# A change to a kernel

A Trainium2 kernel in raw Bass. Each change is traced through the code before it is run; then its result is given, and at the end why.

## The inputs

From the reference program:

~~~python
D_MODEL = 1024
BATCH = 1
SEQ = 512
DEPTH = 1
CHUNK = 64
N_META = 16
PAD = CHUNK - N_META
A_KDIM = 128
A_HEADS = D_MODEL // A_KDIM
A_FDIM = A_HEADS * A_KDIM
A_WIDTH = D_MODEL // 2
A_VDIM = A_WIDTH // A_HEADS
POOL_WINDOWS = (2, 4, 8, 16)
B_GROUPS = 4
B_WIDTH = D_MODEL // 2
B_GDIM = B_WIDTH // B_GROUPS
N_BRANCH = 2
SPLITS = (A_FDIM, 2 * A_FDIM, 2 * A_FDIM + A_WIDTH, 2 * A_FDIM + 2 * A_WIDTH,
          2 * A_FDIM + 2 * A_WIDTH + B_WIDTH, 2 * A_FDIM + 2 * A_WIDTH + B_WIDTH + D_MODEL)
IN_COLS = 2 * A_FDIM + 2 * A_WIDTH + B_WIDTH + N_BRANCH * D_MODEL
D_FF = ((8 * D_MODEL // 3 + 127) // 128) * 128
CONV_W = 3
EPS = 1e-6
DEPTH_2 = 2
HEAD_DIM = 64
N_Q_HEADS = 12
N_KV_HEADS_A = 4
N_MEM_HEADS = 4
N_MEM = 256
MIX_WIDTH = (N_Q_HEADS + N_MEM_HEADS) * HEAD_DIM
W_IN_A = (N_Q_HEADS + 2 * N_KV_HEADS_A + N_MEM_HEADS) * HEAD_DIM
W_IN_B = (3 * N_Q_HEADS + N_MEM_HEADS) * HEAD_DIM
WINDOW = 128
BLOCK = 128
GRID_W = 64
NA_ROWS_MAX = 8
NA_COLS = 16
def setup_inputs(seed=0):
    out = dict(first_inputs(seed))
    for name, value in second_inputs(seed + 1).items():
        if name != "x":
            out[name + "_2"] = value
    return out
def setup_inputs(seed=0):
    import zlib
    import numpy as np
    out = dict(_drawn_inputs(seed))
    spreads = {}
    factors = {'b_f': 8.0,
     'head_norm_g': 2.733,
     'conv_b': 8.0,
     'norm_mix_2': 6.479,
     'norm_ffn_2': 2.726,
     'norm_mem_2': 8.0,
     'norm_final_2': 2.875,
     'sink_a_2': 4.831}
    for name, (base, spread) in spreads.items():
        noise = np.random.default_rng([zlib.crc32(name.encode()), seed]).standard_normal(out[name].shape)
        drawn = base * np.exp(spread * noise) if base else spread * noise
        out[name] = __import__('jax').numpy.asarray(drawn.astype(out[name].dtype))
    for name, factor in factors.items():
        out[name] = (out[name] * factor).astype(out[name].dtype)
    return out
~~~

## The kernel

This version passes the check below. Parts that the changes do not touch are left out, as marked.

~~~python
from contextlib import ExitStack
import concourse.bass as bass
from concourse import mybir
from concourse.alu_op_type import AluOpType as ALU
ACT = mybir.ActivationFunctionType
AX = mybir.AxisListType
F32 = mybir.dt.float32
F32R = mybir.dt.float32r
U8 = mybir.dt.uint8
P = 128
D = 1024
KD = D // P
SEQ = 512
# ... lines 14 to 16 left out
EPS = 1e-6
# ... lines 18 to 25 left out
FT = DFF // P
FH = FT // 2
HD = 64
QH = 12
KVA = 4
MH = 4
AH = QH + MH
NMEM = 256
# ... lines 34 to 36 left out
SLOT = FH * P
UNIT = KD * P
def columns():
    at, n = {}, 0
# ... lines 41 to 43 left out
        at[name] = n
# ... lines 45 to 48 left out
    at, n = {}, 0
    for name, width in (("ident", P), ("ones", P), ("pair_ones", P), ("restart", T1), ("first_counts", 64),
                        ("eps", 1), ("slopes", QH)):
        at[name] = n
# ... lines 53 to 55 left out
def build(nc, t):
    pc, cc = columns(), constant_columns()
    ctx = ExitStack()
    with ctx:
        def sem(name):
            return ctx.enter_context(nc.semaphore(name))
        fixed = [(nc.sbuf_usable_end - nc.sbuf_bytes_remaining + 31) // 32 * 32]
        def sb(at, name, shape, dt=F32):
# ... lines 64 to 72 left out
        lbc = sb(fixed, "lbc", [P, 5, KD])
        stat = sb(fixed, "stat", [P, 13, 6])
# ... lines 75 to 80 left out
        w_hi = [sb(fixed, f"w_hi{i}", [P, SLOT], F32R) for i in range(2)]
        w_lo = [sb(fixed, f"w_lo{i}", [P, SLOT], F32R) for i in range(2)]
        H = sb(fixed, "H", [P, KD, T1])
        z_hi = sb(fixed, "z_hi", [P, KD, T1], F32R)
        z_lo = sb(fixed, "z_lo", [P, KD, T1], F32R)
        region = fixed[0]
        at = [region]
# ... lines 88 to 95 left out
        at = [first_rows]
# ... lines 97 to 102 left out
        at = [scratch]
        sq = [sb(at, f"sq{i}", [P, T1]) for i in range(2)]
        acc = sb(at, "acc", [P, T1])
        rstd = sb(at, "rstd", [P, T1])
        sig = sb(at, "sig", [P, T1])
# ... lines 108 to 111 left out
        at = [scratch + 5 * 4 * T1]
# ... lines 113 to 115 left out
        at = [region + 2 * HEADS * 4 * T1]
        mix_hi = sb(at, "mix_hi", [P, KD, T1], F32R)
        mix_lo = sb(at, "mix_lo", [P, KD, T1], F32R)
        at = [region]
        g_hi = sb(at, "g_hi", [P, FH, T1], F32R)
        g_lo = sb(at, "g_lo", [P, FH, T1], F32R)
# ... lines 122 to 129 left out
        mz_hi = sb(at, "mz_hi", [P, KD, NMEM], F32R)
        mz_lo = sb(at, "mz_lo", [P, KD, NMEM], F32R)
        ur, vr = cv[0], cv[1]
# ... lines 133 to 135 left out
        at = [scratch + 5 * 4 * T1]
        mk_at = at[0]
        mk = sb(at, "mk", [P, 2 * MH, NMEM])
        mv = sb(at, "mv", [P, 2 * 2, NMEM])
# ... lines 140 to 146 left out
        at = [region]
# ... lines 148 to 155 left out
        att_scale = sig
# ... lines 157 to 162 left out
        at = [fixed[0] - 2 * 4 * KD * T1]
# ... lines 164 to 172 left out
        at = [scratch]
        lf = sb(at, "lf", [P, T1])
        kk = sb(at, "kk", [P, T1])
        A = sb(at, "A", [P, T1])
# ... lines 177 to 189 left out
        B = sb(at, "B", [P, T1])
        ps = [ctx.enter_context(nc.psum_tensor(f"ps{i}", [P, 2, 512], F32)) for i in range(4)]
# ... lines 192 to 196 left out
        ones = con[:, cc["ones"]:cc["ones"] + P]
# ... lines 198 to 200 left out
        def vec(name, i=0):
            return par[:, bass.ds(pc[name] + i, 1)]
# ... lines 203 to 215 left out
        hi_done = sem("hi_done")
        lo_done = sem("lo_done")
        used = sem("used")
        ps_free = [sem(f"ps_free{i}") for i in range(2)]
# ... lines 220 to 237 left out
            def at(self, name, count):
                return self.sems[name], count + self.base[name]
# ... lines 240 to 252 left out
        n2, norm_a0, norm_f0, norm_a1, norm_f1 = rounds("late", late_counts, twice, late_counts,
                                                             {**late_counts, "z": KD}, late_counts)
        norm_a, norm_f = (norm_a0, norm_a1), (norm_f0, norm_f1)
        fin_x = sem("fin_x")
        ffn_counts = {"conv": 6 * FH, "sig": 2 * FH, "si": 2 * FH, "g": 2 * FH, "hi": 2 * FH, "lo": 2 * FH}
        f1, *ffn2 = rounds("ffn", ffn_counts, {**ffn_counts, "conv": 0}, {**ffn_counts, "conv": 0})
# ... lines 259 to 264 stand in the diff
        ATT_START = {"s": 12, "ls": 12, "t": 12, "pa": 1, "pd": 1, "y": 2, "out": 3, "bias": 3}
        atts = rounds("att", att_counts, {**att_counts, "sum": 0, "scaled": 14, "q_hi": 12, "q_lo": 12, "va": 2, "vd": 2}, start=ATT_START)
        last = stage("last", "sq", "acc", "z", "turned", "rows", "add", "sum", "root", "inv", "out_dve", "out_pool", "out_act")
        rpb_loaded = [sem(f"rpb_loaded{i}") for i in range(3)]
# ... lines 269 to 277 stand in the diff
            for half in "ab":
                STREAM += [(f"up{l}_{half}", 2 * FH, UNIT), (f"down{l}_{half}", 8, SLOT)]
        UNITS, WIDTHS = {}, []
        for name, count, width in STREAM:
            UNITS[name] = len(WIDTHS)
            WIDTHS += [width] * count
# ... lines 284 to 290 stand in the diff
            FREED[name] = so_far
            so_far = (so_far[0] + a, so_far[1] + b)
# ... lines 293 to 295 left out
        def psv(tokens, i):
            return ps[i][:, :, 0:HALF] if tokens == T1 else ps[i][:, 0, 0:tokens]
# ... lines 298 to 310 left out
        def first_scale(column, rows=P):
            return stat[0:rows, 5, column:column + 1]
        def turned_memory(k):
# ... lines 314 to 319 stand in the diff
            return (ps[0][:, 0, :], ps[0][:, 1, :], ps[1][:, 0, :])[r][:, 0:4 * HD]
        def v_bank(l, half, c):
# ... lines 322 to 327 left out
        HALF_SEQ, DONE = SEQ // 2, (KD - 1) * P
        def last_bank(m, half=0):
# ... lines 330 to 351 left out
        def h_tile(tokens, k):
            return H[:, k, :] if tokens == T1 else H[:, k, META:]
# ... lines 354 to 365 left out
        def cols(w, c0, kt=KD, k0=0, width=P):
            return w[k0 * P:(k0 + kt) * P, bass.ds(c0, width)].rearrange("(k p) c -> p k c", p=P)
# ... lines 368 to 370 left out
        def _(sp):
# ... lines 372 to 376 left out
            def load(n, s, src, kt=KD, width=P):
                sp.wait_ge(lo_done, n + 1)
                sp.dma_start(raw[s][:, 0:kt * width].rearrange("p (k c) -> p k c", k=kt), src)\
                  .then_inc(w_loaded[s], 16)
# ... lines 381 to 407 left out
            def ffn(tag, w_up, w_down):
                for b, half in enumerate("ab"):
                    if tag == "" and b == 1:
                        sp.wait_ge(used, UNITS["up_a"] + 2)
                        sp.dma_start(mem_rows[:, :, :], t["mem_2"][0].rearrange("(c p) d -> p c d", p=P))\
                          .then_inc(mem_loaded, 16)
                        sp.dma_start(att_con[:, :], t["attention_constants"]).then_inc(att_loaded, 16)
                    with sp.Fori(0, FH) as j:
# ... lines 416 to 433 stand in the diff
                    rows = slice(GRID_R - 1 - rq, 2 * GRID_R - 1 - rq)
                    sp.dma_start(rpb_raw[r][rq * BC:(rq + 1) * BC, :, :],
                                 t["rpb"][bass.ds(h, 1), :, rows, :].rearrange("o c r x -> (o c) r x"))\
                      .then_inc(rpb_loaded[r], 16)
            for l in range(2):
# ... lines 439 to 442 left out
                for i in range(qkw // (2 * P)):
                    if l == 1 and 2 <= i < 5:
                        sp.wait_ge(used, n + 2)
# ... lines 446 to 470 left out
        def _(pool):
# ... lines 472 to 510 left out
            def head(h):
# ... lines 512 to 528 left out
            def ffn_low(s, tokens):
                for b in range(2):
                    def body(j):
                        pool.wait_ge(*s.at("hi", b * FH + j + 1))
                        low(gv[:, 0:tokens], g_hi[:, j, 0:tokens], g_lo[:, j, 0:tokens], s["lo"])
                    with pool.Fori(0, FH) as j:
                        body(j)
# ... lines 536 to 542 stand in the diff
                pool.wait_ge(*s.at("q_lo", (8, 12)[l]))
                def biases(h, g, r):
# ... lines 545 to 577 left out
        def _(act):
            def split_hi(n, s, width=UNIT):
                act.wait_ge(w_loaded[s], (n - s) * 8 + 16)
                act.wait_ge(used, n + 1)
                act.activation(w_hi[s][:, 0:width], raw[s][:, 0:width], ACT.Copy).then_inc(hi_done, 1)
# ... lines 583 to 621 left out
            def late_root(s, tokens):
                n, width = pieces(tokens)
                act.wait_ge(*s.at("inv", 1))
                act.activation(stat[0:width, 1, 0:n], stat[0:width, 0, 0:n], ACT.Sqrt).then_inc(s["root"], 1)
# ... lines 626 to 764 left out
            def residual_squares(name, tokens, sems, g=None, g2=None, order=None):
                n, freed = UNITS[name], FREED[name]
# ... lines 767 to 773 left out
                                act.wait_ge(*sems.at("z_lo", m - 1))
                            act.activation(blocked(z), x, ACT.Identity, scale=g(m)).then_inc(sems["z"], 1)
                            act.wait_ge(*sems.at("z", m + 1))
                            act.activation(hi, z, ACT.Copy).then_inc(sems["z_hi"], 1)
                        elif g:
                            act.activation(hi, x, ACT.Identity, scale=g(m)).then_inc(sems["z_hi"], 1)
                        act.activation(square, x, ACT.Square).then_inc(sems["sq"], 1)
                        if g2:
                            act.activation((ur, vr)[s][:, 0:tokens], x, ACT.Square, scale=g2(m))\
                               .then_inc(sems["sq"], 1)
# ... lines 784 to 802 left out
            def memory_split():
                act.wait_ge(mem_turned, 1)
                for k in range(KD):
                    if k >= 4:
# ... lines 807 to 812 stand in the diff
                    act.wait_ge(last["turned"], m + 1)
                    act.activation(out_rows[:, :, m * P:(m + 1) * P],
                                   last_bank(m).rearrange("p (c f) -> p c f", c=CHUNKS), ACT.Copy)\
                       .then_inc(last["rows"], 1)
                act.preload_act_table_set("sqrt_and_others")
                for m in range(KD - 1):
                    s = m % 2
                    act.wait_ge(ps_free[s], freed[s] + 2 + m // 2)
                    if m >= 2:
                        act.wait_ge(last["acc"], m)
                    act.activation(sq[s][:, 0:SEQ], H[:, m, META:], ACT.Square).then_inc(last["sq"], 1)
# ... lines 824 to 846 left out
            def ffn(tag, tokens, s, norm, own, before=None, between=None, **scales):
                for b, half in enumerate("ab"):
# ... lines 849 to 852 left out
                    def body(j, width, first=False):
# ... lines 854 to 859 left out
                        if tag == "":
                            act.wait_ge(*s.at("conv", 3 * jj + 3))
                            act.activation(sig[:, 0:SEQ], cv[2][:, 0:SEQ], ACT.Sigmoid).then_inc(s["sig"], 1)
                        else:
                            act.wait_ge(ps_free[0], FREED[name][0] + 2 + j)
                            act.activation(sig[:, 0:tokens], ur[:, 0:tokens], ACT.Sigmoid).then_inc(s["sig"], 1)
                        split_hi(n + 2 * j + 3, 1, width)
                        act.wait_ge(*s.at("g", jj + 1))
                        act.activation(g_hi[:, j, 0:tokens], gv[:, 0:tokens], ACT.Copy).then_inc(s["hi"], 1)
# ... lines 869 to 873 left out
                    else:
                        peeled(act, FH, body, UNIT, SLOT)
                    if b and between:
# ... lines 877 to 911 stand in the diff
                def rounded_heads(m):
                    act.wait_ge(*s.at("scaled", m + 1))
# ... lines 914 to 917 left out
                    act.activation(hi, tile, ACT.Copy).then_inc(s["q_hi"], 1)
                for m in range(queries + keys + 2):
# ... lines 920 to 922 left out
                    if m == 0 and l == 1:
                        late_root(norm_a[l], SEQ)
# ... lines 925 to 930 stand in the diff
                    for j in range(2):
                        heads = ps[half][j * HD:(j + 1) * HD, 0:1, :]
# ... lines 933 to 937 left out
                        else:
                            head = 2 * (m - queries - keys) + j
# ... lines 940 to 942 left out
                def values_taken(half, count, width):
                    act.wait_ge(used, n + count * (half + 1) + 2)
# ... lines 945 to 954 left out
                def copy(h, memory, b):
                    _, width = span(memory, b)
# ... lines 957 to 997 left out
        def _(dve):
            def split_lo(n, s, width=UNIT):
                dve.wait_ge(hi_done, n + 1)
                dve.tensor_tensor(w_lo[s][:, 0:width], raw[s][:, 0:width], w_hi[s][:, 0:width].bitcast(F32),
                                  ALU.subtract).then_inc(lo_done, 1)
# ... lines 1003 to 1018 left out
                dve.tensor_tensor(yy, y, y, ALU.mult).then_inc(n1["inv"], 1)
                dve.wait_ge(n1["inv"], done + 3)
                dve.tensor_tensor(f, yy, v, ALU.mult).then_inc(n1["inv"], 1)
                dve.wait_ge(n1["inv"], done + 4)
                dve.tensor_scalar(f, f, -0.5, 1.5, ALU.mult, ALU.add).then_inc(n1["inv"], 1)
                dve.wait_ge(n1["inv"], done + 5)
                dve.tensor_tensor(better, y, f, ALU.mult).then_inc(n1["inv"], 1)
# ... lines 1026 to 1065 left out
                dve.tensor_scalar(v, ps[2][0:width, 0, 0:n], 1.0 / D, EPS, ALU.mult, ALU.add).then_inc(s["inv"], 1)
# ... lines 1067 to 1069 left out
                dve.tensor_tensor(yy, y, y, ALU.mult).then_inc(s["inv"], 1)
                dve.wait_ge(*s.at("inv", 3))
                dve.tensor_tensor(f, yy, v, ALU.mult).then_inc(s["inv"], 1)
                dve.wait_ge(*s.at("inv", 4))
                dve.tensor_scalar(f, f, -0.5, 1.5, ALU.mult, ALU.add).then_inc(s["inv"], 1)
                dve.wait_ge(*s.at("inv", 5))
                dve.tensor_tensor(better, y, f, ALU.mult).then_inc(s["inv"], 1)
                dve.wait_ge(*s.at("wide", 1))
            def late_mean(s, tokens):
                n, width = pieces(tokens)
                dve.wait_ge(*s.at("sum", 1))
                dve.tensor_scalar(stat[0:width, 0, 0:n], ps[2][0:width, 0, 0:n], 1.0 / D, EPS, ALU.mult, ALU.add)\
                   .then_inc(s["inv"], 1)
            def late_inverse(s, tokens, row=0, done=1, roots=1):
                n, width = pieces(tokens)
                v, root, y, yy, f, better = (stat[0:width, row + i, 0:n] for i in range(6))
                dve.wait_ge(*s.at("root", roots))
                dve.reciprocal(y, root).then_inc(s["inv"], 1)
                dve.wait_ge(*s.at("inv", done + 1))
                dve.tensor_tensor(yy, y, y, ALU.mult).then_inc(s["inv"], 1)
                dve.wait_ge(*s.at("inv", done + 2))
                dve.tensor_tensor(f, yy, v, ALU.mult).then_inc(s["inv"], 1)
                dve.wait_ge(*s.at("inv", done + 3))
                dve.tensor_scalar(f, f, -0.5, 1.5, ALU.mult, ALU.add).then_inc(s["inv"], 1)
                dve.wait_ge(*s.at("inv", done + 4))
                dve.tensor_tensor(better, y, f, ALU.mult).then_inc(s["inv"], 1)
# ... lines 1096 to 1104 left out
            def keys(h):
                if h:
                    dve.wait_ge(mx["turn"], 10 * (h - 1) + 2)
                    dve.wait_ge(mx["log_k"], h)
                dve.tensor_scalar(kk[:, :], qf[:, 2 * h + 1, :], lbc[:, 2, h:h + 1], lbc[:, 1, h:h + 1],
                                  ALU.mult, ALU.add).then_inc(mx["k"], 1)
# ... lines 1111 to 1126 left out
            dve.tensor_tensor(lbc[:, 4, :], par[:, pc["final_g"]:pc["final_g"] + KD],
                              par[:, pc["mix_g"]:pc["mix_g"] + KD], ALU.mult).then_inc(lb_step, 1)
# ... lines 1129 to 1293 left out
            def residual(name, tokens, sems, g=None, twice=False, order_in=None, order_out=None):
                n, freed = UNITS[name], FREED[name]
                if sems:
                    dve.memset(acc[:, 0:tokens], 0.0).then_inc(sems["acc"], 1)
                    if twice:
                        dve.memset(sig[:, 0:tokens], 0.0).then_inc(sems["acc"], 1)
                def add(m, s, i):
# ... lines 1301 to 1308 left out
                    dve.wait_ge(*sems.at("sq", done + 1))
                    dve.wait_ge(*sems.at("acc", done + 1 + twice))
                    dve.tensor_tensor(sums[:, 0:tokens], sums[:, 0:tokens], x[:, 0:tokens], ALU.add)\
                       .then_inc(sems["acc"], 1)
# ... lines 1313 to 1319 left out
                            dve.wait_ge(*sems.at("z_hi", m + 1))
                            if order_out:
                                dve.tensor_tensor(lo, (ur, vr)[s][:, 0:tokens], hi, ALU.subtract)\
                                   .then_inc(sems["z_lo"], 1)
                            else:
                                dve.scalar_tensor_tensor(lo, h_tile(tokens, m), g(m), hi, ALU.mult, ALU.subtract)\
                                   .then_inc(sems["z_lo"], 1)
# ... lines 1327 to 1346 left out
            def memory_split():
                for k in range(KD):
# ... lines 1349 to 1354 stand in the diff
                for m in range(KD - 1):
                    s = m % 2
                    dve.wait_ge(used, n + m + 3)
                    dve.tensor_tensor(H[:, m, META:], H[:, m, META:], psv(SEQ, s), ALU.add).then_inc(ps_free[s], 1)
                    dve.wait_ge(last["sq"], m + 1)
                    dve.wait_ge(last["acc"], m + 1)
                    dve.tensor_tensor(acc[:, 0:SEQ], acc[:, 0:SEQ], sq[s][:, 0:SEQ], ALU.add).then_inc(last["acc"], 1)
                    if m < 6:
                        split_lo(n + m + 2, s, SLOT)
                for half in range(2):
                    c, lo = 2 * half, half * HALF_SEQ
                    tile = H[:, KD - 1, META + lo:META + lo + HALF_SEQ]
                    dve.wait_ge(used, n + KD + 2 + half)
                    dve.tensor_tensor(tile, tile, ps[1][:, half, 0:HALF_SEQ], ALU.add).then_inc(last["add"], 1)
                    dve.wait_ge(last["add"], half + 1)
# ... lines 1370 to 1372 left out
                    v, root, y, yy, f, better = (stat[:, i, c:c + 2] for i in range(6))
                    done = 6 * half
                    dve.wait_ge(last["sum"], half + 1)
                    dve.tensor_scalar(v, ps[0][:, 1, c:c + 2], 1.0 / D, EPS, ALU.mult, ALU.add).then_inc(last["inv"], 1)
# ... lines 1377 to 1379 left out
                    dve.tensor_tensor(yy, y, y, ALU.mult).then_inc(last["inv"], 1)
                    dve.wait_ge(last["inv"], done + 3)
                    dve.tensor_tensor(f, yy, v, ALU.mult).then_inc(last["inv"], 1)
                    dve.wait_ge(last["inv"], done + 4)
                    dve.tensor_scalar(f, f, -0.5, 1.5, ALU.mult, ALU.add).then_inc(last["inv"], 1)
                    dve.wait_ge(last["inv"], done + 5)
                    dve.tensor_tensor(better, y, f, ALU.mult).then_inc(last["inv"], 1)
# ... lines 1387 to 1390 left out
            def ffn(tag, tokens, s, norm, own, before=None, between=None, **scales):
                for b, half in enumerate("ab"):
# ... lines 1393 to 1396 left out
                    def body(j, width, first=False):
# ... lines 1398 to 1433 left out
                        dve.wait_ge(ps_free[1], FREED[name][1] + 2 + j)
# ... lines 1435 to 1442 left out
                    else:
                        peeled(dve, FH, body, UNIT, SLOT)
                    if b and between:
# ... lines 1446 to 1490 stand in the diff
                first_key, keys = 6, (2, 6)[l]
                def scaled(m):
                    s_, pair = m % 2, m // 2
                    dve.wait_ge(ps_free[s_], freed[s_] + 2 + pair)
# ... lines 1495 to 1498 left out
                    else:
                        head = 2 * (m - first_key - keys)
# ... lines 1501 to 1503 left out
                def rest_heads(m):
# ... lines 1505 to 1511 left out
                    dve.tensor_tensor(lo, tile, hi.bitcast(F32), ALU.subtract).then_inc(s["q_lo"], 1)
# ... lines 1513 to 1516 left out
                for m in range(2 * pairs):
                    if 1 <= m <= first_key + keys:
                        rest_heads(m - 1)
                    split_lo(n + m + 2, m % 2, WIDTHS[n + m + 2])
# ... lines 1521 to 1526 stand in the diff
                    for c in range(2, 4):
                        x = dve.tensor_scalar(v_tok[:, c, half * width:(half + 1) * width],
# ... lines 1529 to 1548 left out
                def copy(h, memory, b):
                    _, width = span(memory, b)
# ... lines 1551 to 1647 left out
        def _(pe):
            uses = [0, 0]
            def products(s, k, w0, rhs_hi, rhs_lo, outs, first, last):
                rounded(s, k, w0, rhs_hi, rhs_lo, outs, first)
                return rest(s, k, w0, rhs_hi, outs, last)
            def rounded(s, k, w0, rhs_hi, rhs_lo, outs, first):
                for rhs, a in ((rhs_hi, first), (rhs_lo, False)):
                    for out, lo, width in outs:
                        pe.matmul(out, w_hi[s][:, w0 + k * P:w0 + (k + 1) * P], rhs[:, lo:lo + width],
                                  start=a, stop=False)
            def rest(s, k, w0, rhs_hi, outs, last):
                for out, lo, width in outs:
                    x = pe.matmul(out, w_lo[s][:, w0 + k * P:w0 + (k + 1) * P], rhs_hi[:, lo:lo + width],
                                  start=False, stop=last)
                return x
            def outs528(i):
                return [(ps[i][:, b, 0:HALF], b * HALF, HALF) for b in range(2)]
            def gemm(name, tokens, count, hi, lo, kt=KD, tile_ready=None, outs_of=None, after_unit=None, in_unit=None):
                n, freed = UNITS[name], FREED[name]
                def pair(i, tile_ready):
                    for s in range(2):
                        pe.wait_ge(ps_free[s], freed[s] + 1 + i)
                        if outs_of:
                            outs = outs_of(s)
                        else:
                            outs = outs528(s) if tokens == T1 else [(ps[s][:, 0, 0:tokens], 0, tokens)]
                        if tile_ready:
                            pe.wait_ge(lo_done, n + 2 * i + s + 3)
                            for k in range(kt):
                                if s == 0:
                                    tile_ready(k)
                                x = products(s, k, 0, hi[:, k, :], lo[:, k, :], outs, k == 0, k == kt - 1)
                                if in_unit and s == 1 and k == 3:
                                    in_unit()
                        else:
                            pe.wait_ge(hi_done, n + 2 * i + s + 1)
                            for k in range(kt):
                                rounded(s, k, 0, hi[:, k, :], lo[:, k, :], outs, k == 0)
                            pe.wait_ge(lo_done, n + 2 * i + s + 3)
                            for k in range(kt):
                                x = rest(s, k, 0, hi[:, k, :], outs, k == kt - 1)
                        x.then_inc(used, 1)
                        if after_unit and tile_ready and s == 0:
                            after_unit()
                if tile_ready:
                    pair(0, tile_ready)
                    with pe.Fori(0, count - 1) as i:
                        pair(i + 1, None)
                else:
                    with pe.Fori(0, count) as i:
                        pair(i, None)
            def late_tile(s):
                return lambda k: pe.wait_ge(*s.at("z_lo", k + 1))
# ... lines 1701 to 1746 left out
            def norm_spread(s, tokens, row=5, done=6, bank=0):
                n, width = pieces(tokens)
                pe.wait_ge(*s.at("inv", done))
                for c in range(n):
                    b, lo = divmod(c * width, HALF) if tokens == T1 else (bank, c * width)
                    x = pe.matmul(ps[3][:, b, lo:lo + width], stat[0:width, row, c:c + 1].to_broadcast([width, P]),
                                  ident[0:width, 0:width], start=True, stop=True)
                x.then_inc(s["wide"], 1)
# ... lines 1755 to 1932 left out
            x.then_inc(used, 1)
# ... lines 1934 to 1936 left out
            gemm("out", T1, 4, mix_hi, mix_lo, KD, lambda k: pe.wait_ge(brs["lo"], k + 3))
            def ffn(tag, tokens, s, norm, between=None):
                normed = SEQ if tag else T1
                for b, half in enumerate("ab"):
                    if b:
                        gemm(f"up{tag}_{half}", tokens, FH, z_hi, z_lo, KD, None, None if tag else conv_outs)
                    else:
                        gemm(f"up{tag}_{half}", tokens, FH, z_hi, z_lo, KD, late_tile(norm),
                             None if tag else conv_outs, lambda: norm_sum(norm, normed),
# ... lines 1946 to 1952 stand in the diff
                             lambda k: pe.wait_ge(*s.at("lo", 2 + b * FH + k)))
            def last_gemm(tile_ready):
                n, freed = UNITS["down1_b"], FREED["down1_b"]
# ... lines 1956 to 1963 left out
                def sums(half):
                    pe.wait_ge(last["acc"], KD)
                    pe.wait_ge(last["sq"], KD + half)
# ... lines 1967 to 1971 left out
                for m in range(KD - 1):
                    s = m % 2
                    outs = [(ps[s][:, 0, :], 0, SEQ)]
# ... lines 1975 to 1989 left out
                    x.then_inc(used, 1)
                pe.wait_ge(ps_free[1], freed[1] + 4)
                pe.wait_ge(lo_done, n + KD + 2)
                for half in range(2):
                    outs = [(ps[1][:, half, 0:HALF_SEQ], half * HALF_SEQ, HALF_SEQ)]
# ... lines 1995 to 2001 left out
                    for k in range(FH):
                        x = rest(1, k, 0, g_hi[:, k, :], outs, k == FH - 1)
# ... lines 2004 to 2009 stand in the diff
                    for c in range(2):
                        x = pe.transpose(turned_memory(k)[:, c * P:(c + 1) * P], mem_rows[:, c, k * P:(k + 1) * P],
# ... lines 2012 to 2052 stand in the diff
                n, freed, s = UNITS[f"v{l}"], FREED[f"out{l}"], atts[l]
                count, kt, width = ((2, 4, KVA * HD), (4, 2, 384))[l]
                def scores(h, r, n_, b, kv):
                    memory = n_ >= QH
                    _, width = span(memory, b)
                    bank = banks(r + b)[:, 0:width]
# ... lines 2059 to 2094 left out
                def turn(h, r, memory, b):
                    _, width = span(memory, b)
# ... lines 2097 to 2103 left out
                def values(h, r, memory, b, kv, n_):
                    _, width = span(memory, b)
                    if b == 0:
                        pe.wait_ge(*s.at("out", h - 2))
                    pe.wait_ge(*(s.at("pd", h + 1) if b == 3 else s.at("pa", 3 * h + (b + 1))))
                    for j in range(width // P):
                        block = key_block(memory, b, j)
                        if memory:
                            v = mv[:, 2 * l + block, (n_ - QH) * HD:(n_ - QH + 1) * HD]
                        else:
                            v = v_tok[:, block, kv * HD:(kv + 1) * HD]
                        x = pe.matmul(y_bank(r)[:, b * HD:(b + 1) * HD], pts[b % 2][:, j * P:(j + 1) * P], v,
                                      start=j == 0, stop=j == width // P - 1)
                    x.then_inc(s["y"], 1)
# ... lines 2118 to 2226 left out
~~~

## The check

Each version is built for the chip and then run in the instruction-level simulator with its race detector on. The run must end, and the outputs must be finite and agree with the reference within bounds. A version can fail by a data race, a semaphore race, a deadlock, NaN or inf, wrong values, a read of memory that it has not written, or a refusal by the build. The simulator fills memory that was never written with NaN and refuses most reads of bytes that still belong to an earlier tile. The race detector takes semaphore waits and drains, with what follows from them, as order. Queue order serves between TensorE's matmuls and transposes, except in the row-tile case below; on another engine it does not order a compute instruction's write after an earlier compute instruction's read, whatever the distance. It also counts as data races, when nothing orders them, two engines on one PSUM bank and 32-partition quadrant, reads included; two matmuls from different row tiles of one tiling mode into one bank and quadrant; and two Pool instructions in which different Q7 cores both read or both write the same 16 partitions, the cores being counted from each operand's start partition. A wait on an engine's compute instruction covers its earlier compute instructions. Most reads of SBUF or PSUM bytes last written under another tensor's name are refused, padding included.

## Change 1, to the kernel above

~~~diff
--- before.py
+++ after.py
@@ -259,6 +259,7 @@
         masks_ready = sem("masks_ready")
         mem_loaded, mem_step, mem_turned = sem("mem_loaded"), sem("mem_step"), sem("mem_turned")
         mem_hi, mem_lo = sem("mem_hi"), sem("mem_lo")
+        mem_keys, mem_values = sem("mem_keys"), sem("mem_values")
         att_counts = {"zero": 1, "scaled": 10, "q_hi": 8, "q_lo": 8, "va": 1, "vd": 1, "s": 4 * AH, "ls": 4 * AH, "max": 4 * MH, "neg": AH, "exp": 4 * AH, "t": 4 * AH,
                       "pa": 3 * AH, "pd": AH, "y": 4 * AH, "sum": QH, "inv": AH, "out": AH, "bias": QH,
                       "turned": KD, "hi": KD, "lo": KD}
@@ -269,9 +270,11 @@
         att_loaded, out_sent = sem("att_loaded"), sem("out_sent")
         STREAM = [("qf", 16, UNIT), ("v", 4, UNIT), ("pinog", 8, UNIT), ("gates", 16, UNIT), ("branch", 8, UNIT),
                   ("out", 8, UNIT)]
-        for half in "ab":
-            STREAM += [(f"up_{half}", 2 * FH, UNIT), (f"down_{half}", 8, SLOT)]
-        STREAM += [("mem", 8, UNIT)]
+        MERGED = [("down", 0), ("down", 1), ("mem", 0), ("down", 2), ("mem", 1), ("down", 3), ("mem", 2), ("down", 4),
+                  ("mem", 3), ("down", 5), ("mem", 4), ("down", 6), ("down", 7), ("mem", 5), ("mem", 6), ("mem", 7)]
+        STREAM += [("up_a", 2 * FH, UNIT), ("down_a", 8, SLOT), ("up_b", 2 * FH, UNIT)]
+        STREAM += [(("down_b" if u == 0 else f"merged{u}"), 1, SLOT if kind == "down" else UNIT)
+                   for u, (kind, _) in enumerate(MERGED)]
         for l in range(2):
             STREAM += [(f"qk{l}", (10, 14)[l], UNIT), (f"v{l}", (2, 8)[l], (UNIT, 2 * 384)[l]),
                        (f"out{l}", 8, UNIT)]
@@ -284,7 +287,6 @@
         FREED, so_far = {}, (0, 0)
         for name, a, b in ([("qf", 8, 8), ("v", 0, 1), ("pinog", 4, 4), ("gates", 8, 8),
                             ("out", 4, 4)] + [(f"{w}_{h}", c, c) for h in "ab" for w, c in (("up", FH), ("down", 4))]
-                           + [("mem", 4, 2)]
                            + [x for l in range(2) for x in
                               [(f"qk{l}", (5, 7)[l], (5, 7)[l]), (f"out{l}", 4, 4)]
                               + [(f"{w}{l}_{h}", c, c) for h in "ab" for w, c in (("up", FH), ("down", 4))]]):
@@ -314,6 +316,9 @@
             return ps[2 + k % 4 // 2][:, k % 2, k // 4 * NMEM:(k // 4 + 1) * NMEM]
         def ls(r, b):
             return (ls_first[:, b, :], ls_second[b][:, :], ls_third[:, b, :])[r]
+        def memory_bank(m, c=0):
+            i, b = (2, m % 4) if m % 4 < 2 else ((3, 1)[m // 4], c)
+            return ps[i][:, b, 0:NMEM]
         def y_slot(head):
             return chunked(y_heads[:, head // 2 * 2, :], 4)[:, :, head % 2 * HD:(head % 2 + 1) * HD]
         def y_bank(r):
@@ -416,18 +421,26 @@
                         n = UNITS[f"up{tag}_{half}"] + 2 * j
                         load(n, 0, cols(w_up, j * P + b * FH * P))
                         load(n + 1, 1, cols(w_up, j * P + (DFF + b * FH * P)))
+                    if tag == "" and b == 1:
+                        downs_and_memory()
+                        continue
                     with sp.Fori(0, 4) as i:
                         n = UNITS[f"down{tag}_{half}"] + 2 * i
                         load(n, 0, cols(w_down, i * (2 * P), FH, b * FH), FH)
                         load(n + 1, 1, cols(w_down, i * (2 * P) + P, FH, b * FH), FH)
+            def downs_and_memory():
+                w_down = t["w_down"][0]
+                for u, (kind, m) in enumerate(MERGED):
+                    n, s = UNITS["down_b"] + u, (UNITS["down_b"] + u) % 2
+                    if kind == "down":
+                        load(n, s, cols(w_down, m * P, FH, FH), FH)
+                        continue
+                    w = t["w_mem_kv_2"][m // 4]
+                    if m % 4 < 2:
+                        load(n, s, cols(w, m % 4 * P))
+                    else:
+                        load(n, s, cols(w, MH * HD, 4, 4 * (m % 2), MH * HD), 4, MH * HD)
             ffn("", t["w_up"][0], t["w_down"][0])
-            n = UNITS["mem"]
-            for l in range(2):
-                w = t["w_mem_kv_2"][l]
-                for s in range(2):
-                    load(n + 4 * l + s, s, cols(w, s * P))
-                for s in range(2):
-                    load(n + 4 * l + 2 + s, s, cols(w, MH * HD, 4, 4 * s, MH * HD), 4, MH * HD)
             def bias_load(h, r):
                 sp.wait_ge(*atts[1].at("bias", h - 2))
                 for rq in range(GRID_R):
@@ -536,7 +549,7 @@
             ffn_low(f1, SEQ)
             for l in range(2):
                 s = atts[l]
-                pool.wait_ge(used, UNITS[("mem", "qk1")[l]] + 2)
+                pool.wait_ge(used, UNITS[f"qk{l}"] + 2)
                 pool.memset(q_mem[HD:, :, :], 0.0).then_inc(s["zero"], 1)
                 pool.wait_ge(*s.at("zero", 1))
                 pool.wait_ge(att_loaded, 16)
@@ -807,6 +820,33 @@
                         act.wait_ge(mem_lo, k - 3)
                     act.activation(mz_hi[:, k, :], turned_memory(k), ACT.Identity, scale=vec("mem_g", k))\
                        .then_inc(mem_hi, 1)
+            def merged_squares():
+                n, freed, sums = UNITS["down_b"], FREED["down_b"], norm_a0
+                for u, (kind, m) in enumerate(MERGED):
+                    act.wait_ge(used, n + u + 3)
+                    split_hi(n + u + 2, (n + u) % 2, WIDTHS[n + u + 2])
+                    if kind == "down":
+                        i = m % 2
+                        x = h_tile(SEQ, m)
+                        act.wait_ge(ps_free[i], freed[i] + 2 + m // 2)
+                        act.activation(z_hi[:, m, 0:SEQ], x, ACT.Identity, scale=lbc[:, 4, m:m + 1])\
+                           .then_inc(sums["z_hi"], 1)
+                        if m >= 2:
+                            act.wait_ge(*sums.at("acc", 2 * m))
+                        act.activation(sq[i][:, 0:SEQ], x, ACT.Square).then_inc(sums["sq"], 1)
+                        act.activation((ur, vr)[i][:, 0:SEQ], x, ACT.Square, scale=vec("final_g", m))\
+                           .then_inc(sums["sq"], 1)
+                    elif m % 4 < 2:
+                        head = MH * (m // 4) + 2 * (m % 4)
+                        act.activation(mk[:, head, :], memory_bank(m), ACT.Copy)
+                        for j in range(2):
+                            x = act.activation(mk[j * HD:(j + 1) * HD, head + 1, :], memory_bank(m)[HD:, :], ACT.Copy)
+                        x.then_inc(mem_keys, 1)
+                    if m == 5 and kind == "mem":
+                        late_root(sums, SEQ)
+                    elif m == 6 and kind == "mem":
+                        act.wait_ge(*sums.at("inv", 9))
+                        act.activation(stat[:, 7, 0:4], stat[:, 6, 0:4], ACT.Sqrt).then_inc(sums["root"], 1)
             def last_squares():
                 n, freed = UNITS["down1_b"], FREED["down1_b"]
                 def rows(m):
@@ -877,35 +917,12 @@
                         between()
                     if b and not norm:
                         last_squares()
+                    elif b and tag == "":
+                        merged_squares()
                     else:
                         residual_squares(f"down{tag}_{half}", tokens, norm if b else None, **(scales if b else {}))
             ffn("", SEQ, f1, norm_a0, n2, memory_rows, memory_split,
                 g=lambda k: lbc[:, 4, k:k + 1], g2=lambda k: vec("final_g", k))
-            n = UNITS["mem"]
-            def memory_keys(l, t_):
-                act.wait_ge(used, n + 4 * l + t_ + 3)
-                head = MH * l + 2 * t_
-                act.activation(mk[:, head, :], ps[t_][:, 0, 0:NMEM], ACT.Copy)
-                for j in range(2):
-                    x = act.activation(mk[j * HD:(j + 1) * HD, head + 1, :], ps[t_][HD:, 0, 0:NMEM], ACT.Copy)
-                x.then_inc(ps_free[t_], 1)
-            split_hi(n + 2, 0)
-            memory_keys(0, 0)
-            split_hi(n + 3, 1)
-            late_root(norm_a0, SEQ)
-            memory_keys(0, 1)
-            split_hi(n + 4, 0)
-            act.wait_ge(*norm_a0.at("inv", 9))
-            act.activation(stat[:, 7, 0:4], stat[:, 6, 0:4], ACT.Sqrt).then_inc(norm_a0["root"], 1)
-            split_hi(n + 5, 1)
-            memory_keys(1, 0)
-            split_hi(n + 6, 0)
-            memory_keys(1, 1)
-            split_hi(n + 7, 1)
-            act.wait_ge(*norm_a0.at("wide", 2))
-            act.activation(att_scale[:, 0:SEQ], ps[3][:, 1, :], ACT.Copy).then_inc(norm_a0["copied"], 1)
-            split_hi(n + 8, 0)
-            split_hi(n + 9, 1)
             def layer(l):
                 n, freed = UNITS[f"qk{l}"], FREED[f"qk{l}"]
                 queries, keys, s = 6, (2, 6)[l], atts[l]
@@ -925,6 +942,9 @@
                     split_hi(n + m + 2, half, WIDTHS[n + m + 2])
                     if m == 0 and l == 1:
                         late_scale(norm_a[l], SEQ, att_scale)
+                    elif m == 0:
+                        act.wait_ge(*norm_a0.at("wide", 2))
+                        act.activation(att_scale[:, 0:SEQ], ps[3][:, 1, :], ACT.Copy).then_inc(norm_a0["copied"], 1)
                     act.wait_ge(used, n + m + 3)
                     if 2 <= m < queries + keys:
                         act.wait_ge(*s.at("q_lo", m - 1))
@@ -1349,6 +1369,51 @@
                     dve.wait_ge(mem_hi, k + 1)
                     dve.scalar_tensor_tensor(mz_lo[:, k, :], turned_memory(k), vec("mem_g", k),
                                              mz_hi[:, k, :].bitcast(F32), ALU.mult, ALU.subtract).then_inc(mem_lo, 1)
+            def merged_residual():
+                n, freed, s = UNITS["down_b"], FREED["down_b"], norm_a0
+                def chain_one():
+                    late_mean(s, SEQ)
+                    late_inverse(s, SEQ)
+                    dve.wait_ge(*s.at("inv", 6))
+                    dve.tensor_tensor(stat[:, 11, 0:4], stat[:, 5, 0:4], stat[:, 5, 0:4], ALU.mult).then_inc(s["inv"], 1)
+                    dve.wait_ge(*s.at("inv", 7))
+                    dve.tensor_tensor(stat[:, 10, 0:4], stat[:, 11, 0:4], ps[2][:, 0, 4:8], ALU.mult)\
+                       .then_inc(s["inv"], 1)
+                    dve.wait_ge(*s.at("inv", 8))
+                    dve.tensor_scalar(stat[:, 6, 0:4], stat[:, 10, 0:4], 1.0 / D, EPS, ALU.mult, ALU.add)\
+                       .then_inc(s["inv"], 1)
+                def chain_two():
+                    late_inverse(s, SEQ, 6, 9, 2)
+                    dve.wait_ge(*s.at("inv", 14))
+                    dve.tensor_tensor(stat[:, 12, 0:4], stat[:, 11, 0:4], stat[:, 5, 0:4], ALU.mult)\
+                       .then_inc(s["inv"], 1)
+                dve.memset(acc[:, 0:SEQ], 0.0).then_inc(s["acc"], 1)
+                dve.memset(sig[:, 0:SEQ], 0.0).then_inc(s["acc"], 1)
+                for u, (kind, m) in enumerate(MERGED):
+                    i = m % 2
+                    if kind == "down":
+                        dve.wait_ge(used, n + u + 3)
+                        dve.tensor_tensor(h_tile(SEQ, m), h_tile(SEQ, m), psv(SEQ, i), ALU.add).then_inc(ps_free[i], 1)
+                    split_lo(n + u + 2, (n + u) % 2, WIDTHS[n + u + 2])
+                    if kind == "down":
+                        dve.wait_ge(*s.at("z_hi", m + 1))
+                        dve.wait_ge(ps_free[i], freed[i] + 2 + m // 2)
+                        dve.scalar_tensor_tensor(z_lo[:, m, 0:SEQ], h_tile(SEQ, m), lbc[:, 4, m:m + 1],
+                                                 z_hi[:, m, 0:SEQ].bitcast(F32), ALU.mult, ALU.subtract)\
+                           .then_inc(s["z_lo"], 1)
+                        for j, (total, x) in enumerate(((acc, sq[i]), (sig, (ur, vr)[i]))):
+                            dve.wait_ge(*s.at("sq", 2 * m + j + 1))
+                            dve.wait_ge(*s.at("acc", 2 * m + j + 1))
+                            dve.tensor_tensor(total[:, 0:SEQ], total[:, 0:SEQ], x[:, 0:SEQ], ALU.add)\
+                               .then_inc(s["acc"], 1)
+                    elif m % 4 == 3:
+                        dve.wait_ge(used, n + u + 3)
+                        l, bank = m // 4, (3, 1)[m // 4]
+                        dve.tensor_copy(mv[:, 2 * l:2 * l + 2, :], ps[bank][:, :, 0:NMEM]).then_inc(mem_values, 1)
+                    if kind == "mem" and m == 5:
+                        chain_one()
+                    elif kind == "mem" and m == 6:
+                        chain_two()
             def last_residual():
                 n = UNITS["down1_b"]
                 dve.memset(acc[:, 0:SEQ], 0.0).then_inc(last["acc"], 1)
@@ -1446,45 +1511,14 @@
                         between()
                     if b and not norm:
                         last_residual()
+                    elif b and tag == "":
+                        merged_residual()
                     else:
                         residual(f"down{tag}_{half}", tokens, norm if b else None, **(scales if b else {}))
             ffn("", SEQ, f1, norm_a0, n2, memory_rows, memory_split, g=lambda k: lbc[:, 4, k:k + 1], twice=True)
-            n = UNITS["mem"]
-            def memory_values(l):
-                dve.wait_ge(used, n + 4 * l + 6)
-                dve.tensor_copy(mv[:, 2 * l:2 * l + 2, :], ps[0][:, :, 0:NMEM]).then_inc(ps_free[0], 1)
             def final_scaled(k):
                 dve.scalar_tensor_tensor(h_tile(SEQ, k), h_tile(SEQ, k), vec("final_g", k), psv(SEQ, 3),
                                          ALU.mult, ALU.mult).then_inc(fin_x, 1)
-            s = norm_a0
-            split_lo(n + 2, 0)
-            split_lo(n + 3, 1)
-            late_mean(s, SEQ)
-            late_inverse(s, SEQ)
-            dve.wait_ge(*s.at("inv", 6))
-            dve.tensor_tensor(stat[:, 11, 0:4], stat[:, 5, 0:4], stat[:, 5, 0:4], ALU.mult).then_inc(s["inv"], 1)
-            dve.wait_ge(*s.at("inv", 7))
-            dve.tensor_tensor(stat[:, 10, 0:4], stat[:, 11, 0:4], ps[2][:, 0, 4:8], ALU.mult).then_inc(s["inv"], 1)
-            dve.wait_ge(*s.at("inv", 8))
-            dve.tensor_scalar(stat[:, 6, 0:4], stat[:, 10, 0:4], 1.0 / D, EPS, ALU.mult, ALU.add).then_inc(s["inv"], 1)
-            split_lo(n + 4, 0)
-            late_inverse(s, SEQ, 6, 9, 2)
-            dve.wait_ge(*s.at("inv", 14))
-            dve.tensor_tensor(stat[:, 12, 0:4], stat[:, 11, 0:4], stat[:, 5, 0:4], ALU.mult).then_inc(s["inv"], 1)
-            memory_values(0)
-            split_lo(n + 5, 1)
-            dve.wait_ge(*s.at("wide", 1))
-            for k in range(3):
-                final_scaled(k)
-            split_lo(n + 6, 0)
-            for k in range(3, 6):
-                final_scaled(k)
-            split_lo(n + 7, 1)
-            for k in range(6, KD):
-                final_scaled(k)
-            split_lo(n + 8, 0)
-            memory_values(1)
-            split_lo(n + 9, 1)
             def layer(l):
                 s = atts[l]
                 n, freed = UNITS[f"qk{l}"], FREED[f"qk{l}"]
@@ -1521,6 +1555,8 @@
                     if m == 0:
                         dve.wait_ge(*norm_a[l].at("copied", 1))
                     scaled(m)
+                    if l == 0 and m < KD:
+                        final_scaled(m)
                 n = UNITS[f"v{l}"]
                 def values_taken(half, count, width):
                     dve.wait_ge(used, n + count * (half + 1) + 2)
@@ -1946,7 +1982,9 @@
                              lambda: norm_spread(norm, normed))
                     if b and between:
                         between()
-                    if b and tag == "1":
+                    if b and tag == "":
+                        merged_gemm(lambda k: pe.wait_ge(*s.at("lo", 2 + FH + k)))
+                    elif b and tag == "1":
                         last_gemm(lambda k: pe.wait_ge(*s.at("lo", 2 + FH + k)))
                     else:
                         gemm(f"down{tag}_{half}", tokens, 4, g_hi, g_lo, FH,
@@ -2004,6 +2042,66 @@
                     x.then_inc(used, 1)
                 sums(1)
                 turn(KD - 1, 1, 2)
+            def merged_gemm(tile_ready):
+                n, freed = UNITS["down_b"], FREED["down_b"]
+                def down(u, m):
+                    s, i = (n + u) % 2, m % 2
+                    outs = [(ps[i][:, 0, :], 0, SEQ)]
+                    pe.wait_ge(ps_free[i], freed[i] + 1 + m // 2)
+                    if m == 0:
+                        pe.wait_ge(lo_done, n + u + 3)
+                        for k in range(FH):
+                            tile_ready(k)
+                            x = products(s, k, 0, g_hi[:, k, :], g_lo[:, k, :], outs, k == 0, k == FH - 1)
+                        return x
+                    pe.wait_ge(hi_done, n + u + 1)
+                    for k in range(FH):
+                        rounded(s, k, 0, g_hi[:, k, :], g_lo[:, k, :], outs, k == 0)
+                    pe.wait_ge(lo_done, n + u + 3)
+                    for k in range(FH):
+                        x = rest(s, k, 0, g_hi[:, k, :], outs, k == FH - 1)
+                    return x
+                def keys(u, m):
+                    s, outs = (n + u) % 2, [(memory_bank(m), 0, NMEM)]
+                    pe.wait_ge(mem_keys, 2 * (m // 4))
+                    pe.wait_ge(hi_done, n + u + 1)
+                    for k in range(KD):
+                        rounded(s, k, 0, mz_hi[:, k, :], mz_lo[:, k, :], outs, k == 0)
+                    pe.wait_ge(lo_done, n + u + 3)
+                    for k in range(KD):
+                        x = rest(s, k, 0, mz_hi[:, k, :], outs, k == KD - 1)
+                    return x
+                def values(u, m):
+                    s = (n + u) % 2
+                    pe.wait_ge(lo_done, n + u + 3)
+                    if m == 6:
+                        pe.wait_ge(ps_free[1], freed[1] + 5)
+                    for kk_ in range(4):
+                        k = 4 * (m % 2) + kk_
+                        for zz, ww, a, b in ((mz_hi, w_hi, k == 0, False), (mz_lo, w_hi, False, False),
+                                             (mz_hi, w_lo, False, k == KD - 1)):
+                            for c in range(2):
+                                x = pe.matmul(memory_bank(m, c), zz[:, k, c * P:(c + 1) * P],
+                                              ww[s][:, kk_ * NMEM:(kk_ + 1) * NMEM], start=a, stop=b)
+                        if (m, kk_) == (6, 1):
+                            pe.wait_ge(*norm_a0.at("acc", 2 * KD + 2))
+                            for i, sums in enumerate((acc, sig)):
+                                for c in range(4):
+                                    y = pe.matmul(ps[2][:, 0, 4 * i + c:4 * i + c + 1], sums[:, c * P:(c + 1) * P],
+                                                  ones[:, 0:1], start=True, stop=True)
+                            y.then_inc(norm_a0["sum"], 1)
+                        elif (m, kk_) == (7, 2):
+                            norm_spread(norm_a0, SEQ)
+                    return x
+                pe.wait_ge(mem_lo, KD)
+                for u, (kind, m) in enumerate(MERGED):
+                    if kind == "down":
+                        x = down(u, m)
+                    elif m % 4 < 2:
+                        x = keys(u, m)
+                    else:
+                        x = values(u, m)
+                    x.then_inc(used, 1)
             def memory_turned():
                 pe.wait_ge(mem_step, 6)
                 for k in range(KD):
@@ -2012,41 +2110,15 @@
                                          ident)
                 x.then_inc(mem_turned, 1)
             ffn("", SEQ, f1, n2, memory_turned)
-            n, freed = UNITS["mem"], FREED["mem"]
-            pe.wait_ge(mem_lo, KD)
-            for l in range(2):
-                for s in range(2):
-                    pe.wait_ge(ps_free[s], freed[s] + 1 + (2 * l, l)[s])
-                    pe.wait_ge(lo_done, n + 4 * l + s + 3)
-                    for k in range(KD):
-                        x = products(s, k, 0, mz_hi[:, k, :], mz_lo[:, k, :], [(ps[s][:, 0, 0:NMEM], 0, NMEM)],
-                                     k == 0, k == KD - 1)
-                    x.then_inc(used, 1)
-                if l == 0:
-                    pe.wait_ge(*norm_a0.at("acc", 2 * KD + 2))
-                    for i, sums in enumerate((acc, sig)):
-                        for c in range(4):
-                            x = pe.matmul(ps[2][:, 0, 4 * i + c:4 * i + c + 1], sums[:, c * P:(c + 1) * P],
-                                          ones[:, 0:1], start=True, stop=True)
-                    x.then_inc(norm_a0["sum"], 1)
-                else:
-                    norm_spread(norm_a0, SEQ, 12, 15, 1)
-                pe.wait_ge(ps_free[0], freed[0] + 2 + 2 * l)
-                for s in range(2):
-                    pe.wait_ge(lo_done, n + 4 * l + s + 5)
-                    for kk_ in range(4):
-                        k = 4 * s + kk_
-                        for zz, ww, a, b in ((mz_hi, w_hi, k == 0, False), (mz_lo, w_hi, False, False),
-                                             (mz_hi, w_lo, False, k == KD - 1)):
-                            for c in range(2):
-                                x = pe.matmul(ps[0][:, c, 0:NMEM], zz[:, k, c * P:(c + 1) * P],
-                                              ww[s][:, kk_ * NMEM:(kk_ + 1) * NMEM], start=a, stop=b)
-                    x.then_inc(used, 1)
-                if l == 0:
-                    norm_spread(norm_a0, SEQ)
             def layer(l):
                 if l == 0:
-                    gemm("qk0", SEQ, 5, z_hi, z_lo, KD, late_tile(norm_a0))
+                    def first_ready(k):
+                        pe.wait_ge(*norm_a0.at("z_lo", k + 1))
+                        if k == 4:
+                            norm_spread(norm_a0, SEQ, 12, 15, 1)
+                        elif k == 7:
+                            pe.wait_ge(mem_values, 2)
+                    gemm("qk0", SEQ, 5, z_hi, z_lo, KD, first_ready)
                 else:
                     gemm("qk1", SEQ, 7, z_hi, z_lo, KD, late_tile(norm_a1), None,
                          lambda: norm_sum(norm_a1, SEQ), lambda: norm_spread(norm_a1, SEQ))
~~~

### Trace

**1. The hunks, in order.**
- New semaphores `mem_keys`, `mem_values`.
- `STREAM`: `down_b` and `mem` become 16 single units in `MERGED` order: d0 d1 m0 d2 m1 d3 m2 d4 m3 d5 m4 d6 d7 m5 m6 m7 (u=0..15).
- `FREED`: the `("mem", 4, 2)` entry goes.
- `memory_bank`: keys in `ps[2]` bank m%4; values of layer 0 in `ps[3]`, of layer 1 in `ps[1]`.
- SP: `downs_and_memory`.
- Pool: the wait moves to `UNITS["qk0"] + 2`.
- ACT: `merged_squares`; the `copied` step moves into `layer(0)`.
- DVE: `merged_residual`; `final_scaled` moves into `layer(0)`.
- PE: `merged_gemm`; `first_ready` in qk0.

**2. Unit numbering.** All preceding counts are even, so n = `UNITS["down_b"]` is even and slot `(n+u)%2` agrees with `split_hi`'s `(n - s) * 8 + 16`. up_b's last trip splits units n and n+1 at SLOT width, and both are downs. Inside the loop, `split_hi(n + u + 2)` and `split_lo(n + u + 2)` take `WIDTHS[n+u+2]`; u=14 and 15 prepare qk0's units 0 and 1, as the old n+8 and n+9 did. SP loads a down as FH*128 columns and a value unit as 4*256 = 1024 = UNIT. The source slices match the old ones: m%2 replaces s. Nothing is out of step.

**3. `ps_free` without mem.** DVE increments it once per down, four on each side, matching `("down", 4)` in `FREED`. The initial value is one, as `freed[s] + 1 + i` shows. For m=6, `freed[1] + 5` means that all four odd downs, d7 included, have been evacuated, so `ps[1]` bank 0 is free. qk0 then wants `freed+1` with freed four higher, which is the same value.

**4. Can key units collide in `ps[2]`?** m0 uses bank 0 and m1 bank 1. Before them `turned_memory` held `ps[2]` and `ps[3]`; `pe.wait_ge(mem_lo, KD)` covers DVE's reads and, through `mem_hi`, ACT's. m4 and m5 wait for `mem_keys` 2, so m0 and m1 have been copied. At (6,1) the sums go into `ps[2]` bank 0, where ACT read m4 at u=10. PE first waits for acc 18; DVE's last add waits for sq 16, which ACT posts at u=12, after its u=10 copies. Ordered. m5's late ACT copy reads bank 1, a different bank.

**5. Value banks.** m2 and m3 accumulate in `ps[3]`, one bank per c, with start only at k=0 and d4 between them on `ps[0]`. The skill's PSUM page says that a starting matmul clears bits only in its own bank, so the interleaved groups are untouched. DVE copies at u=8. The first spread writes `ps[3]` bank 0 at (7,2), after `inv` 6, which DVE posts after that copy. m6 and m7 use `ps[1]`; the copy at u=15 raises `mem_values` to 2, and `first_ready` waits for it at k=7 of qk0's unit 0, before unit 1 writes `ps[1]`.

**6. Counts in the squares.** Two memsets give acc 1 and 2. At m=0 the adds wait for acc 1, 2 and sq 1, 2; at m=3 for acc 7, 8 and sq 7, 8; at m=7 for acc 15, 16 and sq 15, 16, ending at 18. ACT rewrites `sq[i]` and ur/vr after acc 2m, which is both adds of m-2. ACT reads H after `ps_free` `freed[i]+2+m//2`, and DVE's `z_lo` step waits for the same value.

**7. Chains and deadlock.** `inv` runs: mean 1, inverse 2 to 6, then 7, 8, 9; the second inverse 10 to 14, then 15. Near the tail, DVE at u=13 does `split_lo(n+15)` and waits for sum. PE gives sum in u=14, needing lo of n+14 (DVE u=12), `freed[1]+5` and acc 18, all from u≤12. ACT at u=13 supplies root 1 after `inv` 1. PE at u=15 needs lo of n+15, already done, then `inv` 6, which needs only root 1. ACT at u=14 waits for `inv` 9, which chain_one finishes before DVE's u=14 split. PE's qk0 waits for `inv` 15 at k=4, and chain_two needs only root 2. DVE's u=15 copy needs unit 15, which does not depend on qk0. No cycle appears.

**8. The removed `wide` 1 wait.** Does `final_scaled` read `ps[3]` bank 0 unordered? DVE at m=0 waits for `copied`, which ACT posts after `wide` 2, later on PE than `wide` 1. ACT's wait follows `split_hi(n+2)`, which needs unit 0 of qk0 finished, spread included. `m < KD` over ten units gives all eight tiles. ACT's reads of H are covered by DVE's sq waits, and DVE's own earlier reads by its later `inv` waits. Writing `att_scale` (= sig) after `wide` 2 follows PE's sum matmuls over sig.

**9. A later writer of `ps[3]`.** The v0 banks are left out. The lo split of v0's first unit is on DVE at m=8, after `final_scaled(7)`, so any write behind that `lo_done` is ordered; the exact wait is unseen.

**10. SBUF aliasing: mk is now written at u=2, while g, mz and ur/vr are live.** mk and mv start at `scratch + 5*4*T1`, just past sig; mk is 8192 bytes and mv 4096. The address of cv is left out. However, mk's second half (4096 to 8191) and mv's second half (10240 to 12287) must outlive layer 0's FFN, whose body uses ur: `act.activation(sig..., ur...)`. A pair of 2112-byte tiles, cv[0] and cv[1] side by side, would span 4224 bytes (4160 in the columns used), and cannot fit in mk's first 4096 or mv's first 2048 without touching the surviving halves. So, if the pair is contiguous, ur and vr are clear of mk. mz was already live beside mk. mix and sq are live together in "out", so scratch would lie past region+67584, while g ends at region+46464; the definition of scratch itself is unseen. gv's readers finish before d0 ends, through the `lo` waits.

**11. Pool and operands.** The memset of `q_mem` now waits for unit 15, later than before, so neither g nor mz can still be read. The copies and matmuls keep the old shapes and engines; GpSimd gets no PSUM operand. `mem_values` 2 orders mv for PE, and later `hi_done` waits order mk.

**12. Weighing.** No fault was found. The riskiest new access is ACT's early write of mk beside live ur/vr, closed by the survival of mk's second half through layer 0's FFN, subject to the unseen layout. The next is DVE's read of `ps[3]` bank 0, closed by `dve.wait_ge(*norm_a[l].at("copied", 1))`. The forecast is a pass.

Verdict before the run: it passes the check (chance of passing: 82 in 100).

### Result

The version passed the check. It also gave the right result on a Trainium2 chip.

## Why change 1 passed

A near version failed with a data race:

~~~text
PsumBankConflict: PSUM bank conflict (core 0): DVE READ(ps0) and the earlier PE WRITE(ps0) both use PSUM bank 0, partitions 0-31, and nothing orders them: the earlier instruction is PE instruction #5685 and engine DVE is only synchronized with PE instructions through #5673.
Prior Instruction I-10325 :  PE Matmult out=[dt.float32@ps0_set:[[1024, 128], [1, 512]]] in=[dt.float32r@z_hi_64_set+1584:[[4224, 128], [1, 512]], dt.float32r@w_lo0_61_set+384:[[1408, 128], [1, 128]]] start_tensor_calc=False stop_tensor_calc=False tile_size=(128, 128) tile_position=(0, 0) 
[cut]
~~~

From that version to this one:

~~~diff
--- before.py
+++ after.py
@@ -318,5 +318,5 @@
             return (ls_first[:, b, :], ls_second[b][:, :], ls_third[:, b, :])[r]
         def memory_bank(m, c=0):
-            i, b = (2, m % 4) if m % 4 < 2 else ((3, 0)[m // 4], c)
+            i, b = (2, m % 4) if m % 4 < 2 else ((3, 1)[m // 4], c)
             return ps[i][:, b, 0:NMEM]
         def y_slot(head):
@@ -1409,5 +1409,5 @@
                     elif m % 4 == 3:
                         dve.wait_ge(used, n + u + 3)
-                        l, bank = m // 4, (3, 0)[m // 4]
+                        l, bank = m // 4, (3, 1)[m // 4]
                         dve.tensor_copy(mv[:, 2 * l:2 * l + 2, :], ps[bank][:, :, 0:NMEM]).then_inc(mem_values, 1)
                     if kind == "mem" and m == 5:
@@ -2076,5 +2076,5 @@
                     pe.wait_ge(lo_done, n + u + 3)
                     if m == 6:
-                        pe.wait_ge(ps_free[0], freed[0] + 5)
+                        pe.wait_ge(ps_free[1], freed[1] + 5)
                     for kk_ in range(4):
                         k = 4 * (m % 2) + kk_
@@ -2117,4 +2117,6 @@
                         if k == 4:
                             norm_spread(norm_a0, SEQ, 12, 15, 1)
+                        elif k == 7:
+                            pe.wait_ge(mem_values, 2)
                     gemm("qk0", SEQ, 5, z_hi, z_lo, KD, first_ready)
                 else:
~~~

The easiest place to break is the bank of the last value units, m6 and m7. They run directly before qk0, and DVE copies them out with a `tensor_copy` that raises `mem_values` rather than `ps_free`. Since `ps_free` no longer counts that read, qk0's own `ps_free` waits do not cover it.

In this version `memory_bank` puts layer 1's values in `ps[1]`, which qk0 first writes in its second unit. `pe.wait_ge(mem_values, 2)` at k == 7 of the first unit comes before that write in PE's queue. On the near side, `ps_free[1], freed[1] + 5` holds m6 back until DVE has added d7.

The near version used `ps[0]` and had no `mem_values` wait. Its message names a PE Matmult writing `ps0` with `z_hi` as one operand and `w_lo0` as the other, 512 columns wide, which fits qk0's first unit, against a DVE read of `ps0`. The reader is likely the `tensor_copy` into `mv`; the message cuts off before naming it. The deciding rule, from the check and the skill's PSUM page: two engines on one bank and quadrant need an order, reads included.

The trace in hindsight. The forecast was right. Step 5 decided it: "`first_ready` waits for it at k=7 of qk0's unit 0, before unit 1 writes `ps[1]`", together with step 3's count that `freed[1] + 5` means four evacuations. Both hold when recounted. Steps 6 and 7 also recount: acc ends at 18, sq at 16, `inv` at 15.

Step 9 leaves v0's wait open; step 10 rests on the unseen places of cv and scratch, with contiguity guessed. The pass settles those doubts for the simulator, and the right chip result shows no harm there. Step 12 ranked the `mk` aliasing and the `ps[3]` read as riskiest, though the near run shows the value banks to be the tighter place.

To carry over. When a PSUM bank's reader signals a new semaphore instead of the one the next GEMM waits on, find that GEMM's first write to the bank and check that PE waits before it on the new semaphore, or on something else that covers the read.
